# A change to a kernel

A Trainium2 kernel in raw Bass for eight cores. Each change is traced through the code before it is run; then its result is given, and at the end why.

## The inputs

From the reference program:

~~~python
D_MODEL = 1024
BATCH = 8
SEQ = 8192
DEPTH = 2
HEAD_DIM = 64
SWA_Q_HEADS = 8
SWA_KV_HEADS = 2
SWA_WINDOW = 128
FOX_HEADS = 8
BLOCK = 128
D_FF = 2816
CONV_WIDTH = 3
LN_EPS = 1e-5
NEG_INF = -1e30
FOX_GATE_BIAS_INIT = 3.0
DEEPNORM_ALPHA = (2 * DEPTH) ** 0.25
DEEPNORM_BETA = (8 * DEPTH) ** -0.25
SWA_Q = SWA_Q_HEADS * HEAD_DIM
SWA_KV = SWA_KV_HEADS * HEAD_DIM
FOX_W = FOX_HEADS * HEAD_DIM
SPLIT_SIZES = (SWA_Q, SWA_KV, SWA_KV, FOX_W, FOX_W, FOX_W, FOX_HEADS, D_MODEL, D_MODEL)
N_IN = SWA_Q + 2 * SWA_KV + 3 * FOX_W + FOX_HEADS + 2 * D_MODEL
kernel_name = "hybrid_swa_sink_fox_gated_convffn_deepnorm"
def setup_inputs(seed: int = 0) -> dict:
    key = jax.random.key(seed)
    ks = jax.random.split(key, 16)
    f32 = jnp.float32
    L = DEPTH
    beta = DEEPNORM_BETA
    x = jax.random.normal(ks[0], (BATCH, SEQ, D_MODEL), f32)
    ln_mix_g = 1.0 + 0.02 * jax.random.normal(ks[1], (L, D_MODEL), f32)
    ln_mix_b = 0.02 * jax.random.normal(ks[2], (L, D_MODEL), f32)
    col_scale = np.ones((N_IN,), np.float32)
    va0 = SWA_Q + SWA_KV
    col_scale[va0:va0 + SWA_KV] = beta
    vb0 = SWA_Q + 2 * SWA_KV + 2 * FOX_W
    col_scale[vb0:vb0 + FOX_W] = beta
    w_in = jax.random.normal(ks[3], (L, D_MODEL, N_IN), f32) * (D_MODEL ** -0.5) * jnp.asarray(col_scale)
    bias_off = np.zeros((N_IN,), np.float32)
    f0 = SWA_Q + 2 * SWA_KV + 3 * FOX_W
    bias_off[f0:f0 + FOX_HEADS] = FOX_GATE_BIAS_INIT
    b_in = 0.02 * jax.random.normal(ks[4], (L, N_IN), f32) + jnp.asarray(bias_off)
    attn_sinks = 0.5 * jax.random.normal(ks[5], (L, SWA_Q_HEADS), f32)
    w_proj_a = jax.random.normal(ks[6], (L, SWA_Q, D_MODEL), f32) * (SWA_Q ** -0.5) * beta
    w_proj_b = jax.random.normal(ks[7], (L, FOX_W, D_MODEL), f32) * (FOX_W ** -0.5) * beta
    w_out = jax.random.normal(ks[8], (L, D_MODEL, D_MODEL), f32) * (D_MODEL ** -0.5) * beta
    ln_ffn_g = 1.0 + 0.02 * jax.random.normal(ks[9], (L, D_MODEL), f32)
    ln_ffn_b = 0.02 * jax.random.normal(ks[10], (L, D_MODEL), f32)
    w_ffn_in = jax.random.normal(ks[11], (L, D_MODEL, 2 * D_FF), f32) * (D_MODEL ** -0.5) * beta
    conv_w = jax.random.normal(ks[12], (L, CONV_WIDTH, D_FF), f32) * (CONV_WIDTH ** -0.5)
    conv_b = 0.02 * jax.random.normal(ks[13], (L, D_FF), f32)
    w_ffn_out = jax.random.normal(ks[14], (L, D_FF, D_MODEL), f32) * (D_FF ** -0.5) * beta
    return {"x": x, "ln_mix_g": ln_mix_g, "ln_mix_b": ln_mix_b, "w_in": w_in, "b_in": b_in,
            "attn_sinks": attn_sinks, "w_proj_a": w_proj_a, "w_proj_b": w_proj_b, "w_out": w_out,
            "ln_ffn_g": ln_ffn_g, "ln_ffn_b": ln_ffn_b, "w_ffn_in": w_ffn_in, "conv_w": conv_w,
            "conv_b": conv_b, "w_ffn_out": w_ffn_out}
~~~

## The kernel

This version passes the check below. Parts that the changes do not touch are left out, as marked.

~~~python
from collections import deque
from contextlib import ExitStack
import numpy as np
import concourse.bass as bass
import concourse.mybir as mybir
from concourse.bass_utils import run_bass_kernel_spmd
F32 = mybir.dt.float32
BF16 = mybir.dt.bfloat16
AF = mybir.ActivationFunctionType
ALU = mybir.AluOpType
D = 1024
S = 8192
DEPTH = 2
TT = 512
KC = 8
DFF = 2816
FC = DFF // 128
ALPHA = float((2 * DEPTH) ** 0.25)
# ... lines 19 to 28 left out
class Eng:
# ... lines 30 to 33 left out
    def wait(self, *toks):
        for tok in toks:
            if tok is None:
                continue
            if isinstance(tok, list):
                self.wait(*tok)
                continue
            so, v = tok
            if self.waited.get(id(so), 0) >= v:
                continue
            self.waited[id(so)] = v
            self.e.wait_ge(so.sem, v)
    def sig(self, ins):
        self.s.cnt += 1
        ins.then_inc(self.s.sem, 1)
        return (self.s, self.s.cnt)
    def dma(self, out, in_, so, **kw):
        so.cnt += 16
        self.e.dma_start(out=out, in_=in_, **kw).then_inc(so.sem, 16)
        return (so, so.cnt)
class Ring:
    def __init__(self, bufs):
        self.bufs = bufs
        self.free = [None] * len(bufs)
        self.i = 0
    def get(self):
        idx = self.i % len(self.bufs)
        self.i += 1
        return idx, self.bufs[idx], self.free[idx]
def build_program():
    NT = S // TT
    NB = S // 128
    nc = bass.Bass("TRN2", target_bir_lowering=False)
    def din(name, shape, dt=F32):
        return nc.dram_tensor(name, list(shape), dt, kind="ExternalInput").ap()
    def dscr(name, shape, dt):
        return nc.dram_tensor(name, list(shape), dt, kind="Internal").ap()
    xf = din("xf", [NT, 128, KC, TT])
    w1f_in = din("w1f", [DEPTH, 128, 13, KC, 128])
# ... lines 73 to 79 stand in the diff
    b_g = din("b_g", [DEPTH, 128, 16])
    snk = din("snk", [DEPTH, 2, 1, 4])
    ln_in = din("ln", [DEPTH, 128, 4, KC])
    cw_in = din("cw", [DEPTH, 128, 3, FC])
# ... lines 84 to 88 left out
    outT = nc.dram_tensor("outT", [NT, 128, KC, TT], F32, kind="ExternalOutput").ap()
    HB = [dscr(f"HB{l}", [NT, 128, KC, TT], BF16) for l in range(DEPTH)]
    H2 = dscr("H2", [NT, 128, KC, TT], F32)
    W1F = dscr("W1F", [128, 13, KC, 128], BF16)
# ... lines 93 to 99 stand in the diff
    VBP = dscr("VBP", [4, 128, NB, 192], BF16)
    KP = dscr("KP", [8, 3, S], BF16)
    QP = dscr("QP", [8, 3, S], BF16)
    ED = dscr("ED", [8, S], F32)
    OAT = dscr("OAT", [NT, 128, 4, TT], BF16)
    PE = Eng(nc, nc.tensor, "pe")
    ACT = Eng(nc, nc.scalar, "act")
    DVE = Eng(nc, nc.vector, "dve")
    POOL = Eng(nc, nc.gpsimd, "pool")
    SP = Eng(nc, nc.sync, "sp")
# ... lines 110 to 115 left out
    def so(name):
        if name not in sems:
            sems[name] = SemObj(nc, name)
        return sems[name]
# ... lines 120 to 131 left out
    CR = T_("CR", [128, NT + 1, 8], F32)
    t0 = SP.dma(identf[:], c_ident, so("c0"))
# ... lines 134 to 140 stand in the diff
    nc.vector.memset(CR[:, 0, :], 0.0)
    t_const = DVE.sig(nc.vector.memset(tiny[:], 0.0))
    for E in ENGS:
        E.wait(t_const)
    def barrier(extra=()):
        toks = list(extra)
        toks.append(ACT.sig(act(out=tiny[0:1, 0:1], in_=tiny[0:1, 4:5], func=AF.Identity)))
        toks.append(DVE.sig(nc.vector.memset(tiny[0:1, 1:2], 0.0)))
        toks.append(POOL.sig(nc.gpsimd.memset(tiny[0:1, 2:3], 0.0)))
# ... lines 150 to 165 stand in the diff
            w1f = A("w1f", [128, 13, KC, 128], BF16)
            w1v = A("w1v", [128, KC, 648], BF16)
            bq = A("bq", [128, 13], F32)
            bv = A("bv", [128, 648], F32)
            hb = [A(f"hb{i}", [128, KC, TT], BF16) for i in range(2)]
# ... lines 171 to 191 left out
            banks = Ring([es.enter_context(nc.psum_tensor(uniq(f"pa{i}"), [128, 512], F32)) for i in range(2)])
            sps = es.enter_context(nc.psum_tensor(uniq("pas"), [128, 2, 1024], F32))
            ssl = Ring([sps[:, 0, :], sps[:, 1, :]])
            o0 = es.enter_context(nc.psum_tensor(uniq("pao0"), [128, 512], F32))
            o1 = es.enter_context(nc.psum_tensor(uniq("pao1"), [128, 512], F32))
# ... lines 197 to 216 stand in the diff
            SP.dma(skt[0:64, :], snk[l, 1].partition_broadcast(64), so_b)
# ... lines 218 to 220 left out
            ld_tok = [None, None]
# ... lines 222 to 234 stand in the diff
                    else:
                        wt[c] = SP.dma(w1v[:], W1V, so("w1b_13"))
# ... lines 237 to 250 left out
            o_free = [None, None]
            zt_free = [None]
            c_prev = [None]
            def proj(c, T):
                bi, bank, bfree = banks.get()
                PE.wait(bfree, wt[c], ld_tok[T % 2])
# ... lines 257 to 259 left out
            def stage_a(n, kcur, kprv, qt, t_q):
                b = n % 4
                out = []
                for which in ((0, 1) if n > 0 else (1,)):
# ... lines 264 to 277 left out
                    DVE.wait(t_s, afree)
# ... lines 279 to 281 left out
                    ACT.wait(t_a, pfree)
# ... lines 283 to 286 left out
            def stage_pv(n, parts, t_v):
                PE.wait(t_v, o_free[0], o_free[1])
# ... lines 289 to 295 left out
            def stage_n1(t_o):
                di, dn, dfree = denr.get()
                DVE.wait(t_o, dfree)
# ... lines 299 to 305 left out
                ACT.wait(t_l, rfree)
# ... lines 307 to 309 left out
            def stage_n2(n, ri, rt, t_r, oai, oat, oafree):
                b = n % 4
                qs = slice(b * 128, (b + 1) * 128)
                DVE.wait(t_r, oafree)
# ... lines 314 to 327 left out
            for T in range(NT):
# ... lines 329 to 336 left out
                ACT.wait(t_mm, kfree)
                t_q = ACT.sig(act(out=kt[:], in_=bank[:], func=AF.Identity, bias=bq[:, 4:5], scale=1.0))
                banks.free[bi] = t_q
                for c in range(4):
                    bi, bank, t_mm = proj(c, T)
                    ACT.wait(t_mm, qfree)
# ... lines 343 to 354 left out
                for b in range(4):
                    bi, bank, bfree = banks.get()
                    PE.wait(bfree, wt[13])
# ... lines 358 to 390 left out
                for b in range(4):
                    n = 4 * T + b
                    parts_n = stage_a(n, (kt, vt), kprv, qt, t_q)
                    for c2 in range(2):
# ... lines 395 to 397 left out
                        ACT.wait(t_mm, sbfree)
# ... lines 399 to 415 left out
                        if b == 0 and c2 == 1:
                            bi, bank, bfree = banks.get()
                            PE.wait(bfree, t_lf)
# ... lines 419 to 431 left out
                        if b == 1 and c2 == 1:
                            bi, bank, bfree = banks.get()
                            PE.wait(bfree, t_dt)
                            t_tr = PE.sig(mm(bank[0:32, 0:128], lhsT=dt_[:].rearrange("p b h -> p (b h)"), rhs=identf[:], start=True, stop=True))
                            hi, (kp, qp, r1, r2, ed), hfree = csr.get()
                            DVE.wait(t_tr, hfree)
                            t_1 = DVE.sig(nc.vector.tensor_copy(out=kp[:, 0, :], in_=bank[0:32, 0:128]))
                            DVE.wait(t_1)
                            t_2 = DVE.sig(nc.vector.tensor_tensor(out=r1[:], in0=bank[0:32, 0:128], in1=kp[:, 0, :], op=ALU.subtract))
                            DVE.wait(t_2)
                            t_3 = DVE.sig(nc.vector.tensor_copy(out=kp[:, 1, :], in_=r1[:]))
                            DVE.wait(t_3)
# ... lines 444 to 448 left out
                            ACT.wait(t_tr, t_2, hfree)
# ... lines 450 to 453 left out
                            for b2 in range(4):
                                ts = slice(T * TT + b2 * 128, T * TT + (b2 + 1) * 128)
                                ps = slice(b2 * 8, (b2 + 1) * 8)
                                SP.dma(KP[:, :, ts], kp[ps], so(f"pash{hi}"))
                                SP.dma(QP[:, :, ts], qp[ps], so(f"pash{hi}"))
                                tk = SP.dma(ED[:, ts], ed[ps], so(f"pash{hi}"))
# ... lines 460 to 465 stand in the diff
                kar.free[(ki + 2) % 3] = t_mm
                var.free[(vi + 2) % 3] = t_mm
            pn, parts, tv, oai_, oat_, oaf_ = pend_pv
            t_o = stage_pv(pn, parts, tv)
            stage_n2(pn, *stage_n1(t_o), oai_, oat_, oaf_)
            barrier(list(stores.values()))
    def phase_b(l):
        hres = xf if l == 0 else H2
        hdst = outT if l == DEPTH - 1 else H2
        with ExitStack() as es:
# ... lines 476 to 478 left out
            hb = A("hb", [128, KC, TT], BF16)
            oab = A("oab", [128, 4, TT], BF16)
            ob = [A(f"ob{i}", [128, 4, TT], BF16) for i in range(2)]
            mg = A("mg", [128, KC, TT], BF16)
            hb1 = A("hb1", [128, KC, TT], BF16)
            actb = A("actb", [128, FC, TT], BF16)
            gbr = Ring([A(f"gb{i}", [128, TT + 2], F32) for i in range(2)])
            tr = Ring([A(f"t{i}", [128, TT], F32) for i in range(3)])
            thr = Ring([A(f"th{i}", [128, TT], F32) for i in range(2)])
            sqr = Ring([A(f"sq{i}", [128, TT], F32) for i in range(2)])
            tmr = Ring([A(f"tm{i}", [128, TT], F32) for i in range(2)])
            acc_r = A("accr", [128, TT], F32)
# ... lines 491 to 498 stand in the diff
            lnp = A("lnp", [128, 4, KC], F32)
            cwt = A("cwt", [128, 3, FC], F32)
            cbt = A("cbt", [128, FC], F32)
# ... lines 502 to 504 left out
            pr = Ring([A(f"fp{i}", [128, 2, TT], BF16) for i in range(3)])
# ... lines 506 to 511 stand in the diff
            sps = es.enter_context(nc.psum_tensor(uniq("fS"), [128, 2, 2, 512], F32))
            ssl = Ring([sps[:, 0], sps[:, 1]])
            oA = es.enter_context(nc.psum_tensor(uniq("fOA"), [128, 512], F32))
            oB = es.enter_context(nc.psum_tensor(uniq("fOB"), [128, 512], F32))
            banks = Ring([es.enter_context(nc.psum_tensor(uniq(f"pb{i}"), [128, 512], F32)) for i in range(2)])
# ... lines 517 to 525 left out
            t_i = DVE.sig(nc.vector.memset(halo[1][:], 0.0))
            DVE.wait(t_b)
# ... lines 528 to 541 stand in the diff
            wnext = [0]
            wuse = [0]
# ... lines 544 to 550 stand in the diff
                    if any(wbusy[a:a + units]):
                        return
# ... lines 553 to 558 stand in the diff
                    wpos[0] = a + units
                    wnext[0] += 1
            def wget():
                i = wuse[0]
                wuse[0] += 1
                view, tk, a, units = winfo.pop(i)
                return view, tk, (a, units)
            def wdone(span, tok):
                a, units = span
                for u in range(a, a + units):
                    wfree[u] = tok
                    wbusy[u] = False
                wfetch()
# ... lines 572 to 582 left out
            pp_free = [None, None]
# ... lines 584 to 590 stand in the diff
            def load_chunk(i):
# ... lines 592 to 628 left out
            def fox_tile(T):
# ... lines 630 to 645 left out
                Q = qt[T % 2]
                s_out = {}
                def emit_s(ui):
# ... lines 649 to 675 left out
                    ACT.wait(t_s, pfree)
# ... lines 677 to 685 left out
                def emit_pv(ui):
# ... lines 687 to 693 left out
                    if first:
                        PE.wait(o_free[0], o_free[1])
                    PE.wait(t_p)
                    mm(oA[:, c0:TT], lhsT=vch[s][:, jj, 0:128], rhs=pb[:, 0, c0:TT], start=first, stop=fin)
                    t_o = PE.sig(mm(oB[:, c0:TT], lhsT=vch[s][:, jj, 64:192], rhs=pb[:, 1, c0:TT], start=first, stop=fin))
                    pr.free[pi] = t_o
                    if jj == CB - 1 or j == 4 * T + 3:
                        ch_free[s] = t_o
                        load_chunk(ci + 2)
                    if j == 4 * T - 1:
# ... lines 704 to 710 stand in the diff
                        e_free[0] = t_e
                        load_e(i + 1)
# ... lines 713 to 747 stand in the diff
                for ui in range(n + LOOK):
# ... lines 749 to 755 left out
                    if bgq:
                        bgq.popleft()()
                    yield cost
                while bgq:
                    bgq.popleft()()
# ... lines 761 to 767 stand in the diff
            oa_free = [None]
# ... lines 769 to 773 left out
            hb1_free = [None]
# ... lines 775 to 786 stand in the diff
                SP.wait(hb_free[0], oa_free[0])
                hb_tok[0] = SP.dma(hb[:], HB[l][T], so("pbhb"))
# ... lines 789 to 794 left out
            def stats_chunk(h, m, t_r):
                qi, sq, qfree = sqr.get()
                ACT.wait(t_r, qfree)
                t_q = ACT.sig(act(out=sq[:], in_=h[:, m, :], func=AF.Square))
                if m == 0:
                    DVE.wait(t_r, acc["pe"])
                    acc["ar"] = DVE.sig(nc.vector.tensor_copy(out=acc_r[:], in_=h[:, 0, :]))
                    POOL.wait(t_q, acc["pe"])
                    acc["aq"] = POOL.sig(nc.gpsimd.tensor_copy(out=acc_q[:], in_=sq[:]))
                else:
                    DVE.wait(t_r, acc["ar"])
                    acc["ar"] = DVE.sig(nc.vector.tensor_tensor(out=acc_r[:], in0=acc_r[:], in1=h[:, m, :], op=ALU.add))
# ... lines 807 to 813 stand in the diff
                b2, k2, f2 = banks.get()
                PE.wait(acc["aq"], f2)
                t_2 = PE.sig(mm(k2[:], lhsT=onesf[:], rhs=acc_q[:], start=True, stop=True))
                acc["pe"] = t_2
                DVE.wait(t_1)
                t_m = DVE.sig(nc.vector.tensor_scalar(out=mean_s[:], in0=k1[:], scalar1=1.0 / D, scalar2=None, op0=ALU.mult))
                banks.free[b1] = t_m
                DVE.wait(t_m)
                t_v = DVE.sig(nc.vector.tensor_tensor(out=var_s[:], in0=mean_s[:], in1=mean_s[:], op=ALU.mult))
                DVE.wait(t_v, t_2)
                t_v = DVE.sig(nc.vector.scalar_tensor_tensor(out=var_s[:], in0=k2[:], scalar=1.0 / D, in1=var_s[:], op0=ALU.mult, op1=ALU.subtract))
# ... lines 825 to 871 stand in the diff
                        if l < DEPTH - 1:
                            hi, hs, hfree = hst.get()
                            POOL.wait(t_o, hfree)
                            t_h = POOL.sig(nc.gpsimd.tensor_copy(out=hs[:], in_=h[:, m - 1, :]))
                            SP.wait(t_h)
                            hst.free[hi] = SP.dma(HB[l + 1][T, :, m - 1, :], hs[:], so(f"pbhs{hi}"))
                            stores[("hs", hi)] = hst.free[hi]
                            fr.append(t_h)
                        h_free[T % 2] = fr
# ... lines 881 to 887 stand in the diff
                return ins
            def gp(T):
                O = ob[T % 2]
                for m in range(KC):
                    view, wtok, span = wget()
                    PE.wait(wtok, hb_tok[0], oa_tok[0])
                    pair = []
                    for x in range(2):
# ... lines 896 to 902 stand in the diff
                        ACT.wait(t_g, hfree)
                        t_th = ACT.sig(act(out=th[:], in_=bank[:], func=AF.Tanh, bias=bg[:, 8 * x + m:8 * x + m + 1], scale=0.5))
                        banks.free[bi] = t_th
                        tick()
                        yield 4.0
                        bi, bank, bfree = banks.get()
                        src = oab if x == 0 else O
                        if x == 1 and m == 0:
                            PE.wait(ob_tok[T])
                        PE.wait(bfree)
                        t_y = PE.sig(group(view, 16 + 4 * x, src, 4, bank, 0, 4))
                        ti, tb, tfree = tr.get()
                        DVE.wait(t_y, t_th, tfree)
# ... lines 916 to 919 left out
                        tick()
                        yield 4.0
                    wdone(span, t_y)
# ... lines 923 to 928 stand in the diff
                load_hb(T + 1)
            def dense_iter(T):
                h = hbuf[T % 2]
                for m in range(KC):
                    view, wtok, span = wget()
# ... lines 934 to 940 stand in the diff
                    DVE.wait(t_mm, h_tok[T % 2])
# ... lines 942 to 991 stand in the diff
                    banks.free[bi] = t_ge
                    POOL.wait(gfree)
                    t_hl = POOL.sig(nc.gpsimd.tensor_copy(out=gb[:, 0:2], in_=hin[:, f, :]))
                    ti, tb, tfree = tr.get()
                    POOL.wait(t_ge, tfree)
# ... lines 997 to 1028 stand in the diff
                    wdone(span, t_mm)
                    DVE.wait(t_mm)
                    t_r = DVE.sig(nc.vector.scalar_tensor_tensor(out=h[:, m, :], in0=h[:, m, :], scalar=2.0 * ALPHA, in1=bank[:], op0=ALU.mult, op1=ALU.add))
                    banks.free[bi] = t_r
                    stats_chunk(h, m, t_r)
# ... lines 1034 to 1042 stand in the diff
                la = lb = True
                while la or lb:
# ... lines 1045 to 1059 left out
            for _ in fox_tile(0):
                pass
# ... lines 1062 to 1067 stand in the diff
                    for _ in dense_iter(T):
                        pass
            barrier(list(stores.values()))
# ... lines 1071 to 1090 left out
def host_layout(inputs):
    f = lambda a: np.ascontiguousarray(np.asarray(a, dtype=np.float32))
    w_in, b_in = f(inputs["w_in"]), f(inputs["b_in"])
    L = w_in.shape[0]
# ... lines 1095 to 1101 left out
    w1v = parts(w_in[:, :, vcols]).transpose(0, 2, 1, 3)
    blk = lambda w, nm: parts(w).reshape(L, -1, 128, nm, 128).transpose(0, 3, 2, 1, 4)
# ... lines 1104 to 1110 stand in the diff
        wfo=flat(blk(f(inputs["w_ffn_out"]), KC)),
        b_q=fm(b_in[:, fcols]), b_v=f(b_in[:, vcols].reshape(L, 1, 648)), b_g=fm(b_in[:, O_GA:O_GA + 2048]),
# ... lines 1113 to 1121 left out
    common.update(c_ident=ident, c_negm=negm, c_tri=tri, c_swam=swam)
# ... lines 1123 to 1130 left out
~~~

## The check

Each version is built for the chip and then run in the instruction-level simulator with its race detector on. The run must end, and the outputs must be finite and agree with the reference within bounds. A version can fail by a data race, a semaphore race, a deadlock, NaN or inf, wrong values, a read of memory that it has not written, or a refusal by the build. The simulator fills memory that was never written with NaN and refuses most reads of bytes that still belong to an earlier tile.

## Change 1, to the kernel above

~~~diff
--- before.py
+++ after.py
@@ -73,7 +73,7 @@
     w1v_in = din("w1v", [DEPTH, 128, KC, 648])
     wpost_in = din("wpost", [DEPTH, KC, 128, 24 * 128])
     wo_in = din("wo", [DEPTH, KC, 128, 8 * 128])
-    wf_in = din("wf", [DEPTH, FC, 128, 16 * 128])
+    wf_in = din("wf", [DEPTH, 2 * FC, 128, 8 * 128])
     wfo_in = din("wfo", [DEPTH, KC, 128, FC * 128])
     b_q = din("b_q", [DEPTH, 128, 13])
     b_v = din("b_v", [DEPTH, 1, 648])
@@ -93,7 +93,7 @@
     W1V = dscr("W1V", [128, KC, 648], BF16)
     WPOST = dscr("WPOST", [DEPTH, KC, 128, 24 * 128], BF16)
     WO = dscr("WO", [DEPTH, KC, 128, 8 * 128], BF16)
-    WF = dscr("WF", [DEPTH, FC, 128, 16 * 128], BF16)
+    WF = dscr("WF", [DEPTH, 2 * FC, 128, 8 * 128], BF16)
     WFO = dscr("WFO", [DEPTH, KC, 128, FC * 128], BF16)
     QBP = dscr("QBP", [NT, 128, 4, TT], BF16)
     KBP = dscr("KBP", [4, 128, S], BF16)
@@ -134,7 +134,7 @@
     t3 = SP.dma(trif[:], c_tri, so("c3"))
     t1 = POOL.dma(identb[:], c_ident, so("c1"))
     t2 = POOL.dma(negmb[:], c_negm, so("c2"))
-    xc = [POOL.dma(HB[0][0], xf[0], so("xc0"))]
+    xc = [None]
     DVE.wait(t0, t1, t2, t3)
     nc.vector.memset(onesf[:], 1.0)
     nc.vector.memset(eps_t[:], 4.0 * EPS)
@@ -150,16 +150,25 @@
         for E in ENGS:
             E.wait(*toks)
     cast_tok = {}
-    def cast_post(l):
+    def cast_jobs(l):
+        jobs = []
+        def job(dst, src, key):
+            def run():
+                cast_tok[key] = POOL.dma(dst, src, so(f"wc_{key[0]}{key[1]}"))
+            jobs.append(run)
+        if l > 0:
+            for c in range(13):
+                job(W1F[:, c], w1f_in[l, :, c], ("w1", l))
+            job(W1V, w1v_in[l], ("w1", l))
         for m in range(KC):
-            POOL.dma(WPOST[l, m], wpost_in[l, m], so(f"wc{l}"))
+            job(WPOST[l, m], wpost_in[l, m], ("po", l))
         for m in range(KC):
-            cast_tok[l] = POOL.dma(WO[l, m], wo_in[l, m], so(f"wc{l}"))
-    def cast_ffn(l):
-        for f in range(FC):
-            POOL.dma(WF[l, f], wf_in[l, f], so(f"wc{l}"))
+            job(WO[l, m], wo_in[l, m], ("wo", l))
+        for f in range(0, 2 * FC, 2):
+            job(WF[l, f:f + 2], wf_in[l, f:f + 2], ("wf", l))
         for m in range(KC):
-            cast_tok[l] = POOL.dma(WFO[l, m], wfo_in[l, m], so(f"wc{l}"))
+            job(WFO[l, m], wfo_in[l, m], ("wd", l))
+        return deque(jobs)
     def phase_a(l):
         with ExitStack() as es:
             A = lambda name, shape, dt: es.enter_context(nc.sbuf_tensor(uniq(name), shape, dt))
@@ -197,20 +206,16 @@
             wt = [None] * 14
             worder = [4, 0, 1, 2, 3, 13, 5, 6, 7, 8, 9, 10, 11, 12]
             if l == 0:
+                t_x0 = POOL.dma(hb[0][:], xf[0], so("xc0"))
                 for c in worder:
                     if c < 13:
                         wt[c] = POOL.dma(w1f[:, c], w1f_in[0, :, c], so(f"w1_{c}"))
                     else:
                         wt[c] = POOL.dma(w1v[:], w1v_in[0], so("w1_13"))
-                for T in range(1, NT):
-                    xc.append(POOL.dma(HB[0][T], xf[T], so(f"xc{T % 16}")))
-                cast_post(0)
-                cast_ffn(0)
-                for c in range(13):
-                    POOL.dma(W1F[:, c], w1f_in[1, :, c], so("wc_w1"))
-                cast_tok["w1"] = POOL.dma(W1V, w1v_in[1], so("wc_w1"))
-                cast_post(1)
-                cast_ffn(1)
+                jobs = cast_jobs(0)
+                per = -(-len(jobs) // max(1, NT - 2))
+                for T in (1, 2):
+                    xc.append(POOL.dma(HB[0][T], xf[T], so(f"xc{T % 4}")))
             so_b = so("pab")
             SP.dma(bq[:], b_q[l], so_b)
             SP.dma(mk[:], c_swam, so_b)
@@ -222,13 +227,16 @@
             hb_free = [None, None]
             def load(T):
                 p = T % 2
+                if l == 0 and T == 0:
+                    ld_tok[0] = t_x0
+                    return
                 SP.wait(hb_free[p])
                 if l == 0:
                     SP.wait(xc[T])
                 ld_tok[p] = SP.dma(hb[p][:], HB[l][T], ld_sem[p])
             load(0)
             if l > 0:
-                SP.wait(cast_tok["w1"])
+                SP.wait(cast_tok[("w1", l)])
                 for c in worder:
                     if c < 13:
                         wt[c] = SP.dma(w1f[:, c], W1F[:, c], so(f"w1b_{c}"))
@@ -460,6 +468,15 @@
                             csr.free[hi] = tk
                             stores[("sh", hi)] = tk
                     pend_pv = (n, parts_n, t_v, oai, oat, oafree)
+                if l == 0:
+                    POOL.wait(t_mm)
+                    if T == 0:
+                        POOL.dma(HB[0][0], xf[0], so("xc0"))
+                    if T + 3 < NT:
+                        xc.append(POOL.dma(HB[0][T + 3], xf[T + 3], so(f"xc{(T + 3) % 4}")))
+                    for _ in range(per):
+                        if jobs:
+                            jobs.popleft()()
                 hb_free[p] = t_mm
                 qar.free[qi] = t_mm
                 kprv = (kt, vt)
@@ -491,8 +508,8 @@
             acc_q = A("accq", [128, TT], F32)
             mean_s = A("mean", [128, TT], F32)
             var_s = A("vars", [128, TT], F32)
-            rstd_s = A("rstd", [128, TT], F32)
-            nmr_s = A("nmr", [128, TT], F32)
+            rstd_l = [A(f"rstd{i}", [128, TT], F32) for i in range(2)]
+            nmr_l = [A(f"nmr{i}", [128, TT], F32) for i in range(2)]
             hst = Ring([A(f"hst{i}", [128, TT], BF16) for i in range(2)])
             halo = [A(f"halo{i}", [128, FC, 2], F32) for i in range(2)]
             bg = A("bg", [128, 16], F32)
@@ -506,6 +523,7 @@
             er = [A(f"fe{i}", [128, TT], F32) for i in range(2)]
             ua = [A(f"fu{i}", [128, TT], F32) for i in range(2)]
             rec = A("frec", [128, TT], F32)
+            nu = A("fnu", [128, TT], F32)
             kaug = [A(f"fka{i}", [64, TT], BF16) for i in range(2)]
             qaug = [A(f"fqa{i}", [64, TT], BF16) for i in range(2)]
             btr = [A(f"fbt{i}", [128, NB, 8], F32) for i in range(2)]
@@ -528,14 +546,17 @@
             t_bg = DVE.sig(nc.vector.tensor_scalar(out=bg[:], in0=bg[:], scalar1=0.5, scalar2=None, op0=ALU.mult))
             ACT.wait(t_b, t_bg)
             POOL.wait(t_b, t_i)
-            SP.wait(t_i, cast_tok[l])
-            wseq = [(WPOST[l, m], 3, 24 * 128) for m in range(KC)]
+            SP.wait(t_i)
+            jobs = cast_jobs(l + 1) if l + 1 < DEPTH else deque()
+            per = -(-len(jobs) // max(1, NT - 1))
+            post = [(WPOST[l, m], 3, 24 * 128, "po") for m in range(KC)]
+            wseq = list(post)
             for T in range(NT):
-                wseq += [(WO[l, m], 1, 8 * 128) for m in range(KC)]
+                wseq += [(WO[l, m], 1, 8 * 128, "wo") for m in range(KC)]
                 if T + 1 < NT:
-                    wseq += [(WPOST[l, m], 3, 24 * 128) for m in range(KC)]
-                wseq += [(WF[l, f], 2, 16 * 128) for f in range(FC)]
-                wseq += [(WFO[l, m], 3, FC * 128) for m in range(KC)]
+                    wseq += post
+                wseq += [(WF[l, i], 1, 8 * 128, "wf") for i in range(2 * FC)]
+                wseq += [(WFO[l, m], 3, FC * 128, "wd") for m in range(KC)]
             wfree = [None] * NWU
             wbusy = [False] * NWU
             wpos = [0]
@@ -544,7 +565,7 @@
             winfo = {}
             def wfetch():
                 while wnext[0] < len(wseq):
-                    src, units, cols = wseq[wnext[0]]
+                    src, units, cols, key = wseq[wnext[0]]
                     a = wpos[0]
                     if a + units > NWU:
                         a = 0
@@ -553,6 +574,7 @@
                     for u in range(a, a + units):
                         SP.wait(wfree[u])
                         wbusy[u] = True
+                    SP.wait(cast_tok[(key, l)])
                     view = wring[:, a * WUNIT:a * WUNIT + cols]
                     tk = SP.dma(view, src, so(f"wr{wnext[0] % 16}"))
                     winfo[wnext[0]] = (view.rearrange("p (c n) -> p c n", n=128), tk, a, units)
@@ -584,7 +606,7 @@
             ob_tok = {}
             ob_free = [None, None]
             o_free = [None, None]
-            u_free = [None, None]
+            u_free = [None]
             rec_free = [None]
             bt_free = [None, None]
             bgq = deque()
@@ -704,7 +726,7 @@
                         while bgq:
                             bgq.popleft()()
                         i = 4 * T + p
-                        DVE.wait(t_o, u_free[0], u_free[1], e_tok[i])
+                        DVE.wait(t_o, u_free[0], e_tok[i])
                         nc.vector.tensor_tensor(out=ua[0][:], in0=oA[:], in1=er[0][:], op=ALU.mult)
                         t_e = DVE.sig(nc.vector.tensor_tensor(out=ua[1][:], in0=oB[:], in1=er[1][:], op=ALU.mult))
                         o_free[0] = o_free[1] = t_e
@@ -713,35 +735,34 @@
                     if j == 4 * T + 3:
                         while bgq:
                             bgq.popleft()()
-                        DVE.wait(t_o, u_free[0], u_free[1])
+                        DVE.wait(t_o, u_free[0], o_free[0], rec_free[0])
                         if T == 0:
-                            nc.vector.tensor_copy(out=ua[0][:], in_=oA[:])
-                            t_u = DVE.sig(nc.vector.tensor_copy(out=ua[1][:], in_=oB[:]))
+                            nc.vector.tensor_copy(out=nu[0:64, :], in_=oA[0:64, :])
+                            nc.vector.tensor_copy(out=rec[0:64, :], in_=oA[64:128, :])
+                            nc.vector.tensor_copy(out=nu[64:128, :], in_=oB[64:128, :])
+                            t_u = DVE.sig(nc.vector.tensor_copy(out=rec[64:128, :], in_=oB[0:64, :]))
                         else:
-                            DVE.wait(o_free[0])
-                            nc.vector.tensor_tensor(out=ua[0][:], in0=oA[:], in1=ua[0][:], op=ALU.add)
-                            t_u = DVE.sig(nc.vector.tensor_tensor(out=ua[1][:], in0=oB[:], in1=ua[1][:], op=ALU.add))
+                            nc.vector.tensor_tensor(out=nu[0:64, :], in0=oA[0:64, :], in1=ua[0][0:64, :], op=ALU.add)
+                            nc.vector.tensor_tensor(out=rec[0:64, :], in0=oA[64:128, :], in1=ua[0][64:128, :], op=ALU.add)
+                            nc.vector.tensor_tensor(out=nu[64:128, :], in0=oB[64:128, :], in1=ua[1][64:128, :], op=ALU.add)
+                            t_u = DVE.sig(nc.vector.tensor_tensor(out=rec[64:128, :], in0=oB[0:64, :], in1=ua[1][0:64, :], op=ALU.add))
+                            u_free[0] = t_u
                         o_free[0] = o_free[1] = t_u
                         norm(T, p, t_u)
                 def norm(T, p, t_u):
-                    st_ = {}
-                    def recip(x, q):
-                        cs = slice(q * 256, (q + 1) * 256)
-                        DVE.wait(t_u, rec_free[0])
-                        lo, hi = (64, 0) if x == 0 else (0, 64)
-                        st_[x] = DVE.sig(nc.vector.reciprocal(out=rec[hi:hi + 64, cs], in_=ua[x][lo:lo + 64, cs]))
-                    def fin_(x):
-                        hi = 0 if x == 0 else 64
-                        DVE.wait(st_[x], ob_free[T % 2])
-                        tk = DVE.sig(nc.vector.tensor_tensor(out=ob[T % 2][hi:hi + 64, p, :], in0=ua[x][hi:hi + 64, :], in1=rec[hi:hi + 64, :], op=ALU.mult))
-                        u_free[x] = tk
-                        if x == 1:
-                            rec_free[0] = tk
-                            ob_tok[T] = tk
-                    for x in range(2):
-                        for q in range(2):
-                            bgq.append(lambda x=x, q=q: recip(x, q))
-                        bgq.append(lambda x=x: fin_(x))
+                    st_ = [None]
+                    def recip(q):
+                        cs = slice(q * 128, (q + 1) * 128)
+                        DVE.wait(t_u)
+                        st_[0] = DVE.sig(nc.vector.reciprocal(out=rec[:, cs], in_=rec[:, cs]))
+                    def fin_():
+                        DVE.wait(st_[0], ob_free[T % 2])
+                        tk = DVE.sig(nc.vector.tensor_tensor(out=ob[T % 2][:, p, :], in0=nu[:], in1=rec[:], op=ALU.mult))
+                        rec_free[0] = tk
+                        ob_tok[T] = tk
+                    for q in range(4):
+                        bgq.append(lambda q=q: recip(q))
+                    bgq.append(fin_)
                 if T == 1:
                     load_e(4)
                 n = len(units)
@@ -761,7 +782,7 @@
                     yield 0.0
             def fox_cost(T):
                 return 4 * (4 * T * 3.0 + 4 * 4.0)
-            lnq = deque()
+            ln1q, ln2q = deque(), deque()
             hb_tok = [None]
             hb_free = [None]
             oa_tok = [None]
@@ -775,12 +796,13 @@
             act_tok = [None]
             act_free = [None]
             acc = {"ar": None, "aq": None, "pe": None}
-            rs = {"dve": None, "pool": None}
+            rs = [{"t": None, "dve": None, "pool": None} for _ in range(2)]
             stores = {}
-            def tick(n=1):
-                for _ in range(n):
-                    if lnq:
-                        lnq.popleft()()
+            def tick():
+                if ln1q:
+                    ln1q.popleft()()
+                elif ln2q:
+                    ln2q.popleft()()
             def load_hb(T):
                 if T >= NT:
                     return
@@ -807,7 +829,8 @@
                     POOL.wait(t_q, acc["aq"])
                     acc["aq"] = POOL.sig(nc.gpsimd.tensor_tensor(out=acc_q[:], in0=acc_q[:], in1=sq[:], op=ALU.add))
                 sqr.free[qi] = acc["aq"]
-            def ln_stats():
+            def ln_stats(q, i):
+                rstd_s, nmr_s = rstd_l[i], nmr_l[i]
                 b1, k1, f1 = banks.get()
                 PE.wait(acc["ar"], f1)
                 t_1 = PE.sig(mm(k1[:], lhsT=onesf[:], rhs=acc_r[:], start=True, stop=True))
@@ -825,47 +848,52 @@
                 banks.free[b2] = t_v
                 ACT.wait(t_v)
                 t_l = ACT.sig(act(out=var_s[:], in_=var_s[:], func=AF.Ln, bias=eps_t[:, 0:1], scale=1.0))
-                ACT.wait(t_l, rs["dve"])
+                ACT.wait(t_l, rs[i]["dve"])
                 t_r = ACT.sig(act(out=rstd_s[:], in_=var_s[:], func=AF.Exp, scale=-0.5))
                 def nmr():
-                    DVE.wait(t_r, rs["pool"])
-                    rs["t"] = DVE.sig(nc.vector.scalar_tensor_tensor(out=nmr_s[:], in0=mean_s[:], scalar=-1.0, in1=rstd_s[:], op0=ALU.mult, op1=ALU.mult))
-                    POOL.wait(rs["t"])
-                lnq.append(nmr)
-            def ln_pre(h, m, pst):
+                    DVE.wait(t_r, rs[i]["pool"])
+                    rs[i]["t"] = DVE.sig(nc.vector.scalar_tensor_tensor(out=nmr_s[:], in0=mean_s[:], scalar=-1.0, in1=rstd_s[:], op0=ALU.mult, op1=ALU.mult))
+                    POOL.wait(rs[i]["t"])
+                q.append(nmr)
+            def ln_pre(h, m, pst, i):
                 ti, tb, tfree = tmr.get()
-                DVE.wait(rs["t"], tfree)
-                t_a = DVE.sig(nc.vector.tensor_tensor(out=tb[:], in0=h[:, m, :], in1=rstd_s[:], op=ALU.mult))
-                rs["dve"] = t_a
+                DVE.wait(rs[i]["t"], tfree)
+                t_a = DVE.sig(nc.vector.tensor_tensor(out=tb[:], in0=h[:, m, :], in1=rstd_l[i][:], op=ALU.mult))
+                rs[i]["dve"] = t_a
                 POOL.wait(t_a)
-                t_t = POOL.sig(nc.gpsimd.tensor_tensor(out=tb[:], in0=tb[:], in1=nmr_s[:], op=ALU.add))
-                rs["pool"] = t_t
+                t_t = POOL.sig(nc.gpsimd.tensor_tensor(out=tb[:], in0=tb[:], in1=nmr_l[i][:], op=ALU.add))
+                rs[i]["pool"] = t_t
                 pst[m] = (ti, tb, t_t)
-            def ln_post(h, m, pst, gi):
+            def ln_post(h, m, pst, gi, T):
                 ti, tb, t_t = pst[m]
+                if T < NT // 2:
+                    ACT.wait(t_t)
+                    t_o = ACT.sig(act(out=h[:, m, :], in_=tb[:], func=AF.Identity, scale=lnp[:, gi, m:m + 1], bias=lnp[:, gi + 1, m:m + 1]))
+                    tmr.free[ti] = t_o
+                    return t_o
                 DVE.wait(t_t)
                 t_o = DVE.sig(nc.vector.tensor_scalar(out=h[:, m, :], in0=tb[:], scalar1=lnp[:, gi, m:m + 1], scalar2=lnp[:, gi + 1, m:m + 1],
                                                       op0=ALU.mult, op1=ALU.add))
                 tmr.free[ti] = t_o
                 return t_o
-            def queue_ln1(h):
+            def queue_ln1(h, T):
                 pst = {}
                 def step(m):
                     if m < KC:
-                        ln_pre(h, m, pst)
+                        ln_pre(h, m, pst, 0)
                     if m > 0:
-                        t_o = ln_post(h, m - 1, pst, 0)
+                        t_o = ln_post(h, m - 1, pst, 0, T)
                         POOL.wait(t_o, hb1_free[0])
                         hb1_tok[0] = POOL.sig(nc.gpsimd.tensor_copy(out=hb1[:, m - 1, :], in_=h[:, m - 1, :]))
                 for m in range(KC + 1):
-                    lnq.append(lambda m=m: step(m))
+                    ln1q.append(lambda m=m: step(m))
             def queue_ln2(h, T):
                 pst = {}
                 def step(m):
                     if m < KC:
-                        ln_pre(h, m, pst)
+                        ln_pre(h, m, pst, 1)
                     if m > 0:
-                        t_o = ln_post(h, m - 1, pst, 2)
+                        t_o = ln_post(h, m - 1, pst, 2, T)
                         SP.wait(t_o)
                         stores[("h", T % 2)] = tk = SP.dma(hdst[T, :, m - 1, :], h[:, m - 1, :], so(f"pbst{T % 2}"))
                         fr = [tk]
@@ -881,7 +909,7 @@
                         if m == KC:
                             load_h(T + 2)
                 for m in range(KC + 1):
-                    lnq.append(lambda m=m: step(m))
+                    ln2q.append(lambda m=m: step(m))
             def group(view, rows, rhs, n, bank, lo, hi):
                 for k in range(lo, hi):
                     ins = mm(bank[:], lhsT=view[:, rows + k, :], rhs=rhs[:, k, :], start=(k == 0), stop=(k == n - 1))
@@ -896,7 +924,6 @@
                         bi, bank, bfree = banks.get()
                         PE.wait(bfree)
                         group(view, 8 * x, hb, 8, bank, 0, 4)
-                        tick()
                         yield 4.0
                         t_g = PE.sig(group(view, 8 * x, hb, 8, bank, 4, 8))
                         hi, th, hfree = thr.get()
@@ -923,6 +950,10 @@
                     POOL.wait(t_m, mg_free[0])
                     mg_tok[0] = POOL.sig(nc.gpsimd.tensor_tensor(out=mg[:, m, :], in0=pair[0][1][:], in1=pair[1][1][:], op=ALU.add))
                     tr.free[pair[0][0]] = tr.free[pair[1][0]] = mg_tok[0]
+                    if m == 1 or m == 5:
+                        for _ in range(per // 2 + 1):
+                            if jobs:
+                                jobs.popleft()()
                 hb_free[0] = t_y
                 oa_free[0] = t_y
                 ob_free[T % 2] = t_y
@@ -934,7 +965,6 @@
                     bi, bank, bfree = banks.get()
                     PE.wait(wtok, bfree, mg_tok[0])
                     group(view, 0, mg, 8, bank, 0, 4)
-                    tick()
                     yield 4.0
                     t_mm = PE.sig(group(view, 0, mg, 8, bank, 4, 8))
                     wdone(span, t_mm)
@@ -942,50 +972,33 @@
                     t_r = DVE.sig(nc.vector.scalar_tensor_tensor(out=h[:, m, :], in0=h[:, m, :], scalar=2.0 * ALPHA, in1=bank[:], op0=ALU.mult, op1=ALU.add))
                     banks.free[bi] = t_r
                     if m == 0 and T > 0:
-                        ln_stats()
+                        ln_stats(ln2q, 1)
                         queue_ln2(hbuf[(T - 1) % 2], T - 1)
                     stats_chunk(h, m, t_r)
-                    tick()
                     yield 4.0
                 mg_free[0] = t_mm
-                while lnq:
-                    tick()
                 if T + 1 < NT:
+                    if T > 0:
+                        ln2q.popleft()()
                     g = gp(T + 1)
                     for _ in range(2):
                         yield next(g)
-                    ln_stats()
-                    queue_ln1(h)
+                    ln_stats(ln1q, 0)
+                    queue_ln1(h, T)
                     for c in g:
                         yield c
                 else:
-                    ln_stats()
-                    queue_ln1(h)
-                while lnq:
+                    while ln2q:
+                        tick()
+                    ln_stats(ln1q, 0)
+                    queue_ln1(h, T)
+                while ln1q or ln2q:
                     tick()
                 hin, hout = halo[T % 2], halo[(T + 1) % 2]
                 PE.wait(hb1_tok[0])
-                pend = [None]
-                def fin_():
-                    if pend[0] is None:
-                        return
-                    f, ti, tb, hi, th, t_th, bu, banku, t_u = pend[0]
-                    pend[0] = None
-                    DVE.wait(t_th)
-                    t_s = DVE.sig(nc.vector.scalar_tensor_tensor(out=tb[:], in0=th[:], scalar=1.0, in1=tb[:], op0=ALU.add, op1=ALU.mult))
-                    thr.free[hi] = t_s
-                    DVE.wait(t_s, t_u, act_free[0])
-                    act_tok[0] = DVE.sig(nc.vector.tensor_tensor(out=actb[:, f, :], in0=tb[:], in1=banku[:], op=ALU.mult))
-                    banks.free[bu] = act_tok[0]
-                    tr.free[ti] = act_tok[0]
-                for f in range(FC):
-                    view, wtok, span = wget()
-                    bi, bank, bfree = banks.get()
-                    PE.wait(wtok, bfree)
-                    group(view, 0, hb1, 8, bank, 0, 4)
-                    fin_()
-                    yield 4.0
-                    t_g = PE.sig(group(view, 0, hb1, 8, bank, 4, 8))
+                fs = {}
+                t_act = [None] * FC
+                def gate_out(f, bi, bank, t_g):
                     gi, gb, gfree = gbr.get()
                     ACT.wait(t_g, gfree)
                     t_ge = ACT.sig(act(out=gb[:, 2:TT + 2], in_=bank[:], func=AF.Identity))
@@ -997,32 +1010,71 @@
                     t_1 = POOL.sig(nc.gpsimd.tensor_scalar(out=tb[:], in0=gb[:, 2:TT + 2], scalar1=cwt[:, 2, f:f + 1], scalar2=cbt[:, f:f + 1],
                                                            op0=ALU.mult, op1=ALU.add))
                     t_ho = POOL.sig(nc.gpsimd.tensor_copy(out=hout[:, f, :], in_=gb[:, TT:TT + 2]))
-                    yield 4.0
-                    bu, banku, bfree = banks.get()
-                    PE.wait(bfree)
-                    group(view, 8, hb1, 8, banku, 0, 4)
-                    DVE.wait(t_1, t_hl, t_ge)
+                    fs[f] = dict(gi=gi, gb=gb, ti=ti, tb=tb, tap=[t_ge, t_hl, t_1], ho=t_ho)
+                def taps(f):
+                    z = fs[f]
+                    gb, tb = z["gb"], z["tb"]
+                    DVE.wait(z["tap"])
                     t_2 = DVE.sig(nc.vector.scalar_tensor_tensor(out=tb[:], in0=gb[:, 1:TT + 1], scalar=cwt[:, 1, f:f + 1], in1=tb[:], op0=ALU.mult, op1=ALU.add))
                     DVE.wait(t_2)
-                    t_3 = DVE.sig(nc.vector.scalar_tensor_tensor(out=tb[:], in0=gb[:, 0:TT], scalar=cwt[:, 0, f:f + 1], in1=tb[:], op0=ALU.mult, op1=ALU.add))
-                    gbr.free[gi] = [t_3, t_ho]
-                    yield 4.0
-                    t_u = PE.sig(group(view, 8, hb1, 8, banku, 4, 8))
-                    wdone(span, t_u)
+                    z["conv"] = DVE.sig(nc.vector.scalar_tensor_tensor(out=tb[:], in0=gb[:, 0:TT], scalar=cwt[:, 0, f:f + 1], in1=tb[:], op0=ALU.mult, op1=ALU.add))
+                    gbr.free[z["gi"]] = [z["conv"], z["ho"]]
+                def tanh_(f):
+                    z = fs[f]
                     hi, th, hfree = thr.get()
-                    ACT.wait(t_3, hfree)
-                    t_th = ACT.sig(act(out=th[:], in_=tb[:], func=AF.Tanh, scale=0.5))
-                    pend[0] = (f, ti, tb, hi, th, t_th, bu, banku, t_u)
-                    yield 4.0
+                    ACT.wait(z["conv"], hfree)
+                    z["hi"], z["th"] = hi, th
+                    z["tanh"] = ACT.sig(act(out=th[:], in_=z["tb"][:], func=AF.Tanh, scale=0.5))
+                def silu_(f):
+                    z = fs[f]
+                    DVE.wait(z["tanh"])
+                    z["silu"] = DVE.sig(nc.vector.scalar_tensor_tensor(out=z["tb"][:], in0=z["th"][:], scalar=1.0, in1=z["tb"][:], op0=ALU.add, op1=ALU.mult))
+                    thr.free[z["hi"]] = z["silu"]
+                def fin_(f):
+                    z = fs.pop(f)
+                    DVE.wait(z["silu"], z["t_u"], act_free[0])
+                    t_act[f] = DVE.sig(nc.vector.tensor_tensor(out=actb[:, f, :], in0=z["tb"][:], in1=z["banku"][:], op=ALU.mult))
+                    banks.free[z["bu"]] = t_act[f]
+                    tr.free[z["ti"]] = t_act[f]
+                for i in range(FC + 3):
+                    if i < FC:
+                        view, wtok, span = wget()
+                        bi, bank, bfree = banks.get()
+                        PE.wait(wtok, bfree)
+                        group(view, 0, hb1, 8, bank, 0, 4)
+                    if i >= 3:
+                        fin_(i - 3)
+                    if 1 <= i <= FC:
+                        taps(i - 1)
+                    if i < FC:
+                        yield 4.0
+                        t_g = PE.sig(group(view, 0, hb1, 8, bank, 4, 8))
+                        wdone(span, t_g)
+                        gate_out(i, bi, bank, t_g)
+                        yield 4.0
+                    if 2 <= i < FC + 2:
+                        z = fs[i - 2]
+                        view, wtok, span = wget()
+                        z["bu"], z["banku"], bfree = banks.get()
+                        PE.wait(wtok, bfree)
+                        group(view, 0, hb1, 8, z["banku"], 0, 4)
+                        silu_(i - 2)
+                        yield 4.0
+                        z["t_u"] = t_u = PE.sig(group(view, 0, hb1, 8, z["banku"], 4, 8))
+                        wdone(span, t_u)
+                    if 1 <= i <= FC:
+                        tanh_(i - 1)
+                    if 2 <= i < FC + 2:
+                        yield 4.0
                 hb1_free[0] = t_u
-                POOL.wait(t_ho)
-                fin_()
                 for m in range(KC):
                     view, wtok, span = wget()
                     bi, bank, bfree = banks.get()
-                    PE.wait(wtok, bfree, act_tok[0])
+                    PE.wait(wtok, bfree)
                     for lo in range(0, FC, 4):
-                        ins = group(view, 0, actb, FC, bank, lo, min(FC, lo + 4))
+                        hi = min(FC, lo + 4)
+                        PE.wait(t_act[hi - 1])
+                        ins = group(view, 0, actb, FC, bank, lo, hi)
                         if lo + 4 < FC:
                             yield 4.0
                     t_mm = PE.sig(ins)
@@ -1034,9 +1086,9 @@
                     yield 2.0
                 act_free[0] = t_mm
                 if T == NT - 1:
-                    ln_stats()
+                    ln_stats(ln2q, 1)
                     queue_ln2(h, T)
-                    while lnq:
+                    while ln2q:
                         tick()
             def merge(ga, ca, gb_, cb):
                 a = b = 0.0
@@ -1062,6 +1114,9 @@
             wfetch()
             merge(fox_tile(1), fox_cost(1), gp(0), 192.0)
             for T in range(NT):
+                if T == NT - 1:
+                    while jobs:
+                        jobs.popleft()()
                 if T + 2 < NT:
                     merge(fox_tile(T + 2), fox_cost(T + 2), dense_iter(T), 784.0)
                 else:
@@ -1104,7 +1159,9 @@
     wa = f(inputs["w_proj_a"])[:, qa_cols, :]
     wpost = np.concatenate([blk(w_in[:, :, O_GA:O_GA + D], KC), blk(w_in[:, :, O_GB:O_GB + D], KC), blk(wa, KC), blk(f(inputs["w_proj_b"]), KC)], axis=3)
     wffn = f(inputs["w_ffn_in"])
-    wf = np.concatenate([blk(wffn[:, :, :DFF], FC), blk(wffn[:, :, DFF:], FC)], axis=3)
+    wg, wu = blk(wffn[:, :, :DFF], FC), blk(wffn[:, :, DFF:], FC)
+    order = [w for i in range(FC + 2) for w in ([wg[:, i]] if i < FC else []) + ([wu[:, i - 2]] if i >= 2 else [])]
+    wf = np.stack(order, axis=1)
     flat = lambda w: np.ascontiguousarray(w.reshape(w.shape[0], w.shape[1], 128, -1))
     return dict(
         w1f=f(w1f), w1v=f(w1v), wpost=flat(wpost), wo=flat(blk(f(inputs["w_out"]), KC)), wf=flat(wf),
~~~

### Trace

**Step 1. The hunks, in order.**
- `wf_in`, `WF`: [DEPTH, 44, 128, 1024] in place of [DEPTH, 22, 128, 2048].
- `xc = [None]`: the early cast of `xf[0]` into `HB[0][0]` is removed.
- `cast_jobs`: one semaphore per weight kind and layer; jobs are deferred.
- Phase A, l=0: `hb[0]` is loaded straight from `xf[0]`. `HB[0][T]` casts on `xc{T%4}`, and the jobs, go into the T loop.
- Phase B buffers: `rstd_l`, `nmr_l` doubled, new `nu` (6 KiB more per partition). `mean_s`, `var_s` and the two-buffer `tmr` stay single.
- `wseq`/`wfetch`: WF in 44 one-unit fetches, with a wait on the cast per kind.
- Fox end: `nu`/`rec` filled from `oA`/`oB`, four reciprocals in place, one multiply.
- `lnq` splits into `ln1q` (priority) and `ln2q`; `rs` per index; posts go to ACT for T < 8.
- Dense: some ticks removed, LN2 of T-1 may overlap LN1 of T, FFN pipelined over FC+3 trips.
- Host: WF stacked in gate/up order.

**Step 2. xc semaphores, NT=16.** Does a later increment meet an earlier wait? xc0 gets 16 (`t_x0`), 32 (`HB[0][0]`, T=0), then 48 for `HB[0][4]` at T=1. The wait for xc[4] is at 48, which needs all three DMAs. The 64 is issued at T=5 after `POOL.wait(t_mm)`, whose PE work lies behind tile 4's load. The other semaphores have one DMA in flight. `HB[0][0]`, read in phase B, is covered by the same wait at 48. `xc[3]` is appended at T=0. Closed.

**Step 3. Cast jobs.** Layer 0: 8+8+22+8 = 46 jobs, per = ceil(46/14) = 4, done at T=11. Layer 1: 14+46 = 60, three at m=1 and three at m=5 make 6 per `gp`, done in the tenth `gp`; a drain stands at T=15 too. Each key is waited for only at its last token, the full count (wf: 22·16 = 352). `cast_tok[("w1", l)]` exists before phase A of layer 1. Closed.

**Step 4. Weight order.** Host: g0, g1, g2, u0, g3, u1, ..., g21, u19, u20, u21: 44 blocks. Device: trip i takes gate i if i < 22, then up i-2 if i is 2 to 23. These agree. `wr{...%16}` could have two fetches in flight on one semaphore only if NWU exceeds 16; NWU is left out, so this stays undecided.

**Step 5. FFN rings.** Banks: gate 0 takes b0, gate 1 b1, gate 2 b0, up 0 b1. At i=3 gate 3 takes b0, `fin_(0)` is emitted and frees b1, and up 1 takes b1. Middle trips repeat this. At i=22 up 20 takes b0 after gate 21's evacuation; at i=23 `fin_(20)` is emitted and up 21 takes b1, freed by `fin_(19)`. `tr` (3): `fin_(i-3)` precedes `gate_out(i)`. `gbr` (2): `taps(i-1)` precedes it. `thr` (2): `silu_(i-2)` precedes `tanh_(i-1)`. The output matmuls wait for `t_act[hi - 1]`, and DVE tokens complete in count order. Sound.

**Step 6. Fox end.** `rec[0:64]` takes `oA[64:128]` from PSUM and `ua[0][64:128]` from SBUF: one PSUM and one SBUF input, both at partition 64, which is legal for VectorE. `nu`, `rec` reuse waits `rec_free[0]`, the last multiply; the reciprocals wait `t_u`; the multiply waits the last reciprocal. `ua` reuse waits `u_free[0]`. Closed.

**Step 7. mean_s and var_s, shared by LN1 and LN2.** At T=1, m=0, `ln_stats(ln2q, 1)` queues `nmr` and then nine steps for tile 0. The m loop has no tick now. `ln2q.popleft()()` emits `nmr`, which reads `mean_s` and waits for `t_r`, so ACT has finished with `var_s`. Next, `next(g)` runs twice: the first stops after half a group, the second passes one `tick()`. `ln1q` is empty, so ln2 step(0) is emitted, with `DVE.wait(rs[1]["t"])`. Only then does `ln_stats(ln1q, 0)` overwrite both. Those two are safe.

**Step 8. tmr, also shared.** What does that one tick leave open? Step(0) runs `ln_pre(h, 0, pst, 1)`: eight gets per LN keep the ring even, so it takes slot 0. DVE writes `tb`, POOL adds `nmr_l[1]` in place. Its `ln_post` stands in step(1), which is not yet emitted, so `tmr.free[0]` still holds an old token.

From here `tick()` prefers `ln1q`. In `gp(2)`, m=0:
- after x=0's y: ln1 `nmr`;
- after x=1's tanh: step(0), `ln_pre` m=0 takes slot 1;
- after x=1's y: step(1), whose `ln_pre` for m=1 takes slot 0 before any post of LN2's m=0.

That `ln_pre` runs `DVE.wait(rs[i]["t"], tfree)`. `rs[0]["t"]` is a DVE token; `tfree` is the post of the previous LN. Neither covers POOL's pending `nc.gpsimd.tensor_tensor(out=tb[:], in0=tb[:], in1=nmr_l[i][:])` on slot 0 from LN2.

**Step 9. Does another wait order DVE behind that POOL add?** Between them DVE waits `t_r` and `rs[0]["pool"]` (LN1 of the last tile), and `t_y`, `t_th`, `tfree` of `tr`, whose two next buffers were last freed by DVE in `fin_`. The ln_stats matmul waits `acc["aq"]`, emitted before the add. `ln_post` of LN1 m=0, which waits for a newer POOL token, is emitted after `ln_pre` of m=1, and at T < 8 it is on ACT. Fox lines between are partly left out and could order it by chance. At T=14, however, `T + 2 < NT` is false, no fox work is merged, and `gp(15)` gives the same sequence. There DVE's write and POOL's read and write of slot 0 have nothing between them. The Trainium skill's overview states that engines run in parallel and synchronize only through semaphores. This is a data race.

**Step 10. The values too.** LN1 m=1, 3, 5, 7 all use slot 0. Ten ticks later ln2 step(1) takes slot 1 and runs `ln_post(h, 0, ...)` on slot 0, which now holds LN1's m=7. Chunk 0 of tile T-1 is wrong whatever the timing, for T=1 to 14. At T=8 the LN2 post is on ACT while LN1's are on DVE, so its read also carries only the old `t_t`.

**Step 11. Space.** The 6 KiB growth cannot be summed with `wring` and the chunk buffers left out. No finding.

**Step 12. Weighing.** The casts, the fox tail and the FFN pipeline hold. The fault is the two-slot `tmr` shared by two interleaved normalisations: an LN2 chunk sits in slot 0 between pre and post while LN1 takes that slot with a stale free token. Wrong values follow on every schedule, but they show only at the final comparison. The unordered DVE write against POOL's in-place add is met during the run, where the race detector should stop it first. The forecast is a data race, with wrong values as the second choice.

Verdict before the run: it fails with a data race (chance of passing: 4 in 100).

### Result

The version failed with a data race.

~~~text
RaceCondition: Single-core race (core 0)
WRITE(tm0_78) without proper synchronization with prior op WRITE(tm0_78) which is Pool instruction #219, but this WRITE is only synchronized with Pool instructions through #218.
Prior Instruction I-11155 :  PL TensorTensor out=[dt.float32@tm0_78_set:[[512, 128], [1, 512]]] in=[dt.float32@tm0_78_set:[[512, 128], [1, 512]], dt.float32@nmr1_87_set:[[512, 128], [1, 512]]] op=AluOpType.add  update:S[s_pool]++1
Current Instruction I-11214 : DVE TensorTensor out=[dt.float32@tm0_78_set:[[512, 128], [1, 512]]] in=[dt.float32@h1_61_set+512:[[4096, 128], [1, 512]], dt.float32@rstd0_84_set:[[512, 128], [1, 512]]] op=AluOpType.mult  update:S[s_dve]++1
~~~

## Trying a fix

Steps 8 to 10 found it: LN1's I-11214 (`h1`, `rstd0`) rewrites `tm0` past LN2's Pool add I-11155 (`nmr1`), #219, while DVE covers only #218. Each normalisation needs its own slot; post before pre makes one each enough, without more SBUF.

~~~diff
--- before.py
+++ after.py
@@ -504,5 +504,5 @@
             thr = Ring([A(f"th{i}", [128, TT], F32) for i in range(2)])
             sqr = Ring([A(f"sq{i}", [128, TT], F32) for i in range(2)])
-            tmr = Ring([A(f"tm{i}", [128, TT], F32) for i in range(2)])
+            tmr = [Ring([A(f"tm{i}", [128, TT], F32)]) for i in range(2)]
             acc_r = A("accr", [128, TT], F32)
             acc_q = A("accq", [128, TT], F32)
@@ -857,5 +857,5 @@
                 q.append(nmr)
             def ln_pre(h, m, pst, i):
-                ti, tb, tfree = tmr.get()
+                ti, tb, tfree = tmr[i].get()
                 DVE.wait(rs[i]["t"], tfree)
                 t_a = DVE.sig(nc.vector.tensor_tensor(out=tb[:], in0=h[:, m, :], in1=rstd_l[i][:], op=ALU.mult))
@@ -870,18 +870,19 @@
                     ACT.wait(t_t)
                     t_o = ACT.sig(act(out=h[:, m, :], in_=tb[:], func=AF.Identity, scale=lnp[:, gi, m:m + 1], bias=lnp[:, gi + 1, m:m + 1]))
-                    tmr.free[ti] = t_o
+                    tmr[gi // 2].free[ti] = t_o
                     return t_o
                 DVE.wait(t_t)
                 t_o = DVE.sig(nc.vector.tensor_scalar(out=h[:, m, :], in0=tb[:], scalar1=lnp[:, gi, m:m + 1], scalar2=lnp[:, gi + 1, m:m + 1],
                                                       op0=ALU.mult, op1=ALU.add))
-                tmr.free[ti] = t_o
+                tmr[gi // 2].free[ti] = t_o
                 return t_o
             def queue_ln1(h, T):
                 pst = {}
                 def step(m):
+                    if m > 0:
+                        t_o = ln_post(h, m - 1, pst, 0, T)
                     if m < KC:
                         ln_pre(h, m, pst, 0)
                     if m > 0:
-                        t_o = ln_post(h, m - 1, pst, 0, T)
                         POOL.wait(t_o, hb1_free[0])
                         hb1_tok[0] = POOL.sig(nc.gpsimd.tensor_copy(out=hb1[:, m - 1, :], in_=h[:, m - 1, :]))
@@ -891,8 +892,9 @@
                 pst = {}
                 def step(m):
+                    if m > 0:
+                        t_o = ln_post(h, m - 1, pst, 2, T)
                     if m < KC:
                         ln_pre(h, m, pst, 1)
                     if m > 0:
-                        t_o = ln_post(h, m - 1, pst, 2, T)
                         SP.wait(t_o)
                         stores[("h", T % 2)] = tk = SP.dma(hdst[T, :, m - 1, :], h[:, m - 1, :], so(f"pbst{T % 2}"))
~~~

Every `ln_pre` now waits for the post of the same normalisation's previous chunk, which itself waits for the Pool add, so `tb` is never rewritten while pending. All tokens waited for are emitted earlier, so no cycle arises, and SBUF does not grow. The remaining risk is a second fault in code not yet reached: later tiles, deferred casts, layer 1, or left-out lines. Steps 2 to 7 make that the smaller part. Chance of passing: 82 in 100.

The patched version passed the check.

The run confirms that one slot per normalisation, with each post before the next pre, removes the fault; the patched version was not run on a chip. It cures the fault and keeps `ln1q` and `ln2q` interleaved. It gives up an overlap inside one normalisation: the multiply of chunk m must now wait for the post of chunk m-1. The ring split and the reordering were tested only together.

## Why change 1 failed

In a ring like this one, a slot may be taken again only once a token that covers its last use has been recorded, so that the next user can wait for it. The Trainium skill's overview gives the ground: engines synchronize only through semaphores. Before the change one `lnq`, drained by `while lnq:` before LN1, kept the two normalisations apart. A chip would be harmed: by the code's order LN2's chunk 0 is overwritten on any timing (not run on a chip).

The trace in hindsight. The forecast of a data race was right, and by the true cause. Step 8 decided it, and it holds.

Step 9 left open whether unprinted fox lines order the pair by chance; the message shows that none did for the named pair. Which tile it belongs to is not printed. Step 10's wrong values were not seen in a run, since the race stopped it first; in the patched version LN1 cannot take LN2's slot.

Step 4's doubt over the `wr` semaphores and step 11's over space rest on left-out lines. The patched version keeps both unchanged, so neither stops the check.

To carry over. When one work queue is split into two with a priority, list every ring both still share, and check that no job of one queue can take the same slot between the other's get and the post that sets its free token.
